# A change to a kernel

A Trainium2 kernel in Tile. Each change is traced through the code before it is run; then its result is given, and at the end why.

## The inputs

From the reference program:

~~~python
D_MODEL = 1024
BATCH = 1
SEQ = 512
DEPTH = 2
N_MIXERS = 2
HEAD_SIZE = 64
N_HEADS = D_MODEL // HEAD_SIZE
DECAY_LORA = max(32, int(round(D_MODEL ** 0.5 * 1.8 / 32)) * 32)
AAA_LORA = max(32, int(round(D_MODEL ** 0.5 * 1.8 / 32)) * 32)
GATE_LORA = max(32, int(round(D_MODEL ** 0.8 * 0.6 / 32)) * 32)
D_FF = int(round(8 * D_MODEL / 3 / 256)) * 256
CONV_WIDTH = 31
N_RWKV = (DEPTH + 1) // 2
N_CONV = DEPTH // 2
RMS_EPS = 1e-6
LN_EPS = 1e-5
GN_EPS = 64e-5
L2_EPS = 1e-12
kernel_name = 'hybrid_rwkv7_conformer_macaron'
_first_inputs = setup_inputs
_narrow_inputs = setup_inputs
~~~

The reference program's inputs, by name, type and shape:

~~~text
x: float32 [1, 512, 1024]
norm_gains: float32 [2, 3, 1024]
ffn_w_gate: float32 [2, 2, 1024, 2816]
ffn_w_up: float32 [2, 2, 1024, 2816]
ffn_w_down: float32 [2, 2, 2816, 1024]
rwkv_mu: float32 [1, 6, 1024]
rwkv_w_rkv: float32 [1, 3, 1024, 1024]
rwkv_w0: float32 [1, 1024]
rwkv_w1: float32 [1, 1024, 64]
rwkv_w2: float32 [1, 64, 1024]
rwkv_a0: float32 [1, 1024]
rwkv_a1: float32 [1, 1024, 64]
rwkv_a2: float32 [1, 64, 1024]
rwkv_g1: float32 [1, 1024, 160]
rwkv_g2: float32 [1, 160, 1024]
rwkv_k_k: float32 [1, 1024]
rwkv_k_a: float32 [1, 1024]
rwkv_r_k: float32 [1, 16, 64]
rwkv_ln_gain: float32 [1, 1024]
rwkv_ln_bias: float32 [1, 1024]
rwkv_w_out: float32 [1, 1024, 1024]
conv_w_in: float32 [1, 1024, 2048]
conv_b_in: float32 [1, 2048]
conv_dw: float32 [1, 31, 1024]
conv_dw_b: float32 [1, 1024]
conv_ln_gain: float32 [1, 1024]
conv_ln_bias: float32 [1, 1024]
conv_w_out: float32 [1, 1024, 1024]
conv_b_out: float32 [1, 1024]
final_norm: float32 [1024]
~~~

## The kernel

This version passes the check below. Parts that the changes do not touch are left out, as marked.

~~~python
import heapq
import math
from contextlib import ExitStack
import numpy as np
import concourse.bass as bass
import concourse.bacc as bacc
import concourse.tile as tile
from concourse import mybir
from concourse.bass_utils import run_bass_kernel_spmd
F32 = mybir.dt.float32
F32R = mybir.dt.float32r
I32 = mybir.dt.int32
AF = mybir.ActivationFunctionType
ALU = mybir.AluOpType
P = 128
T = 512
D = 1024
NB = D // P
F = 2816
FB = F // P
GRP = 11
WT = 8
CH = 64
NC = T // CH
TB = T // P
H = T // 2
HB = TB // 2
GL = 80
CW = 31
RMS_EPS = 1e-6
LN_EPS = 1e-5
GN_EPS = 64e-5
L2_EPS = 1e-12
DEC = math.exp(-0.5)
SLOT = 520
NSLOT = 76
WB = 2
YW = 6
LOOK = 60
AHEAD = 3
VECS = ["g0", "g1", "g2", "g3", "g4", "g5", "fin",
        "mu0", "mu1", "mu2", "mu3", "mu4", "mu5",
        "w0", "a0", "kk", "ka", "rk", "lng", "lnb",
        "cba", "cbg", "dwb", "clg", "clb", "cbo"]
VIX = {n: i for i, n in enumerate(VECS)}
LEVELS = [16, 32]
TAPS = [(22, 9)] * 4 + [(12, 7)] * 4
HJ = 11
DEFER = 600
DKIND = ("v", "w")
WG = [(0, 8)]
ORDER = """K(0,1,2,3)+X("lora")+X("mr")+W2(0,1)+R(0,1)+A(0)+W2(2,3)+R(2,3)+A(1)
+K(4,5)+W2(4,5)+R(4,5)+K(6,7)+W2(6,7)+R(6,7)+X("g1")+X("mv")+V(0,1)
+B(0)+V(2,3)+A(2)+B(1)+V(4,5)+A(3)+B(2)+V(6,7)+A(4)+B(3)+A(5)+W(0,(0,8))+X("prep",1,0)
+B(4)+F(2)+A(6)+B(5)+F(2)+A(7)+B(6)+F(2)+B(7)""".replace("\n", "")
def cols(h):
    return slice(0, T) if h == 2 else slice(h * H, h * H + H)
def program():
    def gu(f, js, h=2):
        return [("gu", f, j, h) for j in js]
    def dn(f, js, last, h=2):
        return [("dn", f, tuple(js), m, h, last) for m in range(NB)]
    def ffn(f, j0=0):
        g = GRP if j0 < GRP else FB
        out = gu(f, range(j0, g)) + dn(f, range(g), g == FB)
        if g < FB:
            out += gu(f, range(g, FB)) + dn(f, range(g, FB), True)
        return out
    fill = gu(1, range(HJ), 0)
    K = lambda *ps: [("k", p) for p in ps]
    R = lambda *ps: [("r", p) for p in ps]
    V = lambda *ps: [("v", p) for p in ps]
    W2 = lambda *ps: [("w2", p) for p in ps]
    A = lambda u: [("a", u)]
    B = lambda u: [("b", u)]
    W = lambda h, g: [("w", h, m, g) for m in range(NB)]
    F = lambda n: [fill.pop(0) for _ in range(min(n, len(fill)))]
    out = [("prep", 0, 2)] + ffn(0) + [("rwkv",)]
    out += eval(ORDER, {}, dict(K=K, R=R, V=V, W2=W2, A=A, B=B, W=W, F=F, X=lambda *s: [s]))
    out += fill
    out += [("w", 1, m, g) for g in WG for m in range(NB)] + [("prep", 1, 2)] + gu(1, range(HJ), 1) + ffn(1, HJ)
    out += [("prep", 2, 2)] + ffn(2)
    out += [("conv",), ("prep", 3, 2)] + ffn(3)
    return out
PROG = program()
def constants():
    i = np.arange(CH)
    s, t = i[:, None], i[None, :]
    two = lambda m: np.concatenate([m, m], 0).astype(np.float32)
    parts = {}
    parts["ones"] = np.ones((P, P), np.float32)
    parts["ident"] = np.eye(P, dtype=np.float32)
    parts["bones"] = np.kron(np.eye(2), np.ones((CH, CH))).astype(np.float32)
    for h in range(2):
        e = np.zeros((2, 1))
        e[h] = 1
        parts[f"id{h}"] = np.kron(e, np.eye(CH))
        parts[f"cen{h}"] = np.kron(e, np.eye(CH) - 1.0 / CH)
    strict, incl = (t > s), (t >= s)
    parts["gm"] = two(np.concatenate([strict, incl], 1))
    parts["id16"] = np.broadcast_to(np.eye(16).reshape(1, 256), (P, 256)).astype(np.float32)
    for b in LEVELS:
        parts[f"m{b}"] = two((s // (2 * b) == t // (2 * b)) & (s // b > t // b))
    parts["reset"] = np.broadcast_to((np.arange(T) % CH != 0), (P, T)).astype(np.float32)
    parts["sel"] = np.kron(np.eye(2), np.ones((CH, 1))).astype(np.float32)
    offs, o = {}, 0
    for k, v in parts.items():
        offs[k] = (o, o + v.shape[1])
        o += v.shape[1]
    return offs, np.concatenate(list(parts.values()), 1).astype(np.float32)
COFF, CARR = constants()
class Op:
    __slots__ = ("i", "engs", "meth", "args", "kw", "touch", "cost", "need", "succ", "ready",
                 "end", "eng", "aset", "rows", "bulk", "key")
SIGSET = {"Sigmoid": 1, "Tanh": 2, "Exp": 3, "Silu": 4}
class Sched:
    LAT = 0.2
    WINDOW = 1500
    TICK = 10.24 / 3
    WARM = 3072
    SMALL = 350
    MARG = 1.25
    def __init__(self, tc):
        self.tc = tc
        self.nc = tc.nc
        self.ops = []
        self.extra = []
        self.defer = 0
        self.hist = {}
        self.cap = {}
        self.tiles = {}
        self.vector = _Rec(self, "vector")
        self.scalar = _Rec(self, "scalar")
        self.gpsimd = _Rec(self, "gpsimd")
        self.tensor = _Rec(self, "tensor")
        self.sync = _Rec(self, "sync")
        self.both = _Rec(self, "vector", "gpsimd")
        self.copier = _Rec(self, "scalar", "vector")
    def tile(self, pool, shape, dtype, name, tag, bufs):
        t = pool.tile(shape, dtype, name=name, tag=tag, bufs=bufs)
        self.cap[tag] = bufs
        self.tiles[t.tensor.name] = tag
        return t
    @staticmethod
    def box(ap):
        dims = [tuple(d) for d in ap.ap]
        off = ap.offset
        name = ap.tensor.name
        if ap.space == bass.MemoryType.DRAM:
            return name, 0, 1, off, off + sum((n - 1) * s for s, n in dims) + 1
        ps, pn = dims[0]
        p0 = off // ps if ps else 0
        f0 = off - p0 * ps
        if ap.space == bass.MemoryType.PSUM:
            return name, p0, p0 + pn, 0, T
        return name, p0, p0 + pn, f0, f0 + sum((n - 1) * s for s, n in dims[1:]) + 1
    def after(self, eng, ap, n=1):
        self.extra.append([eng, ap, n])
    def add(self, engs, meth, args, kw):
        op = Op()
        op.i = len(self.ops)
        op.engs, op.meth, op.args, op.kw = engs, meth, args, kw
        op.need, op.succ, op.ready, op.end, op.eng = 0, [], 0.0, None, None
        op.aset, op.rows, op.bulk = None, 0.0, False
        op.key = (op.i + (self.defer if engs[0] == "tensor" else 0), op.i)
        aps = [a for a in args if isinstance(a, bass.AP)]
        aps += [a for a in kw.values() if isinstance(a, bass.AP)]
        n = 1
        for s, c in tuple(aps[0].ap)[1:]:
            n *= c
        if engs[0] == "tensor":
            op.bulk = args[1].dtype == F32R
            op.rows = n * (1 if op.bulk or meth == "transpose" else 2) * args[1].ap[0][1] / P
        op.cost = {e: self.price(e, meth, args, kw, aps, n) for e in engs}
        if meth == "activation":
# ... lines 176 to 178 left out
        for k, ap in enumerate(aps):
# ... lines 180 to 185 left out
            for e in h:
                o, w, a0, a1, b0, b1 = e
                if a0 < p1 and p0 < a1 and b0 < f1 and f0 < b1:
                    if (w or wr) and o is not op:
                        deps.add(o.i)
                    if wr and p0 <= a0 and a1 <= p1 and f0 <= b0 and b1 <= f1:
                        continue
                keep.append(e)
            keep.append((op, wr, p0, p1, f0, f1))
            self.hist[name] = keep
        for x in self.extra:
            if x[0] != engs[0]:
                continue
            x[2] -= 1
            name, p0, p1, f0, f1 = self.box(x[1])
            for o, w, a0, a1, b0, b1 in self.hist[name]:
                if w and a0 < p1 and p0 < a1 and b0 < f1 and f0 < b1 and o is not op:
                    deps.add(o.i)
        self.extra = [x for x in self.extra if x[2]]
        for d in deps:
            self.ops[d].succ.append(op)
        op.need = len(deps)
        self.ops.append(op)
    @staticmethod
    def lag(a, b):
        if b == "tensor":
            return 0.0 if a == "tensor" else 0.26
        if a == "tensor":
            return 0.2
        return 0.1 if a == b == "gpsimd" else 0.14
    def price(self, e, meth, args, kw, aps, n):
        if meth == "dma_start":
            op_n = n * aps[0].ap[0][1] * 4
            return op_n / 320e3 if e == "sync" else (4.4 if aps[0].space == bass.MemoryType.DRAM else 2.9 if op_n < 1e5 else 4.2)
        if e == "tensor":
            lhs = args[1]
            k, m = lhs.ap[0][1], lhs.ap[1][1]
            if lhs.dtype == F32R:
                return max(0.107, n * 0.4219e-3)
            if meth == "transpose":
                return 0.109
            full = max(0.2, n * 1.676e-3)
            return full if m > 64 else max(0.08, n * 0.95e-3)
        psum = any(a.space == bass.MemoryType.PSUM for a in aps)
        if e == "vector":
            if meth == "tensor_scalar" and not psum:
                return 0.115 + n * 0.9e-3 if n >= CH else 0.08
            fast = meth == "tensor_copy" and not psum
            ptr = sum(1 for a in aps[1:] if a.ap[0][1] >= CH and a.ap[1][1] == 1 and len(a.ap) == 2)
            return (66 + n * (0.5 if fast else 1.0)) / 960 + (0.06 if ptr and n >= CH else 0)
        if e == "scalar":
            ptr = sum(1 for a in aps[2:])
# ... lines 238 to 242 left out
        if meth == "tensor_scalar":
            return 0.14 + n * 5.2e-3
        return 0.11 + n * (2.23e-3 if len([a for a in aps if a.ap[1:]]) > 2 else 1.1e-3)
    def order(self):
        ops = self.ops
        users = {}
        for op in ops:
            for t in op.touch:
                users.setdefault(t, []).append(op.i)
        left = {t: len(u) for t, u in users.items()}
        ev = {}
        for t, u in users.items():
            ev.setdefault(self.tiles[t], []).append((u[0], 1, t))
            ev[self.tiles[t]].append((u[-1], -1, t))
        for l in ev.values():
            l.sort(key=lambda v: (v[0], -v[1]))
        evpos = {g: 0 for g in ev}
        live, free_at = {g: 0 for g in ev}, {g: [0.0] * self.cap[g] for g in ev}
        state = {t: 0 for t in users}
        win, act, warm = 0, 0.0, False
        clock = {"vector": 0.0, "scalar": 0.0, "gpsimd": 0.0, "tensor": 0.0, "sync": 0.0}
        dma = [0.0]
        aset = [None]
        ready = {e: [] for e in clock}
        ready["bulk"] = []
        done = [False] * len(ops)
        front = 0
        for op in ops:
            if op.need == 0:
                for e in op.engs:
                    heapq.heappush(ready[e], op.key)
        out = []
        def fits(op):
            new = {}
            for t in op.touch:
                if state[t] == 0:
                    new.setdefault(self.tiles[t], []).append(t)
            when = 0.0
            for g, ts in new.items():
                k = live[g] + len(ts)
                if k > self.cap[g]:
                    return None
                when = max(when, sorted(free_at[g])[len(ts) - 1])
                if op.i == front:
                    continue
                cnt = k
                l = ev[g]
                j = evpos[g]
                while j < len(l) and (l[j][0] < front and state[l[j][2]] == 2):
                    j += 1
                evpos[g] = j
                skip = set(ts)
                while j < len(l) and l[j][0] < op.i:
                    i, d, t = l[j]
                    j += 1
                    if t in skip:
                        continue
                    if d > 0:
                        if state[t] == 0:
                            cnt += 1
                            if cnt > self.cap[g]:
                                return None
                    elif state[t] != 2:
                        cnt -= 1
            return when
        total = len(ops)
        while len(out) < total:
            best = None
            for e, h in ready.items():
                if e == "bulk":
                    continue
                tmp, cand, n = [], None, 0
                while h and n < LOOK:
                    k = heapq.heappop(h)
                    i = k[1]
                    if done[i]:
                        continue
                    tmp.append(k)
                    n += 1
                    op = ops[i]
                    if i > front + self.WINDOW:
                        continue
                    if len(op.engs) > 1:
                        o = [x for x in op.engs if x != e][0]
                        if max(clock[o], op.ready) + op.cost[o] < max(clock[e], op.ready) + op.cost[e]:
                            continue
                    w = fits(op)
                    if w is None:
                        continue
                    st = max(clock[e], op.ready, w)
                    if cand is None or st < cand[0] - 1e-9:
                        cand = (st, i)
                    if st <= clock[e] + 1e-9:
                        break
                for k in tmp:
                    heapq.heappush(h, k)
                if cand and (best is None or cand < best[:2]):
                    best = (cand[0], cand[1], e)
            if best is None:
                f = ops[front]
                raise RuntimeError(f"cannot place {f.meth} {f.touch} {live} {f.need} {[t for t in state if state[t] == 1]}")
            st, i, e = best
            op = ops[i]
            if e == "tensor" and not op.bulk and st <= clock[e] + 0.3:
                rest = (win + 1) * self.TICK - st
                low = 0 < rest and act + self.SMALL * rest < self.WARM * self.MARG
                h = ready["bulk"]
                while low and h:
                    kj = heapq.heappop(h)
                    j = kj[1]
                    if done[j]:
                        continue
                    o = ops[j]
                    w = fits(o)
                    if w is not None and max(o.ready, w) <= st + 0.05:
                        st = max(clock[e], o.ready, w)
                        i, op = j, o
                    else:
                        heapq.heappush(h, kj)
                    break
            c = op.cost[e]
            if e == "tensor":
                while st >= (win + 1) * self.TICK:
                    warm, act, win = act >= self.WARM, 0.0, win + 1
                c *= 1 if warm else 2
                rest = (win + 1) * self.TICK - st
                f = min(1.0, rest / c)
                act += f * op.rows
                if f < 1:
                    warm, act, win = act >= self.WARM, (1 - f) * op.rows, win + 1
            if op.meth == "dma_start":
                clock[e] = st + (0.06 if e == "sync" else 0.09)
                if e == "sync":
                    dma[0] = max(dma[0], st) + c
                    op.end = dma[0] + 2.3
                else:
                    op.end = st + c
            else:
                if op.aset and op.aset != aset[0]:
                    if not (op.aset == 2 and aset[0]):
                        c += 1.3
                        aset[0] = op.aset
                op.end = st + c
                clock[e] = op.end
            op.eng = e
            done[i] = True
            out.append(op)
            while front < total and done[front]:
                front += 1
            for t in op.touch:
                g = self.tiles[t]
                if state[t] == 0:
                    state[t] = 1
                    live[g] += 1
                    free_at[g].remove(min(free_at[g]))
                left[t] -= 1
                if left[t] == 0:
                    state[t] = 2
                    live[g] -= 1
                    free_at[g].append(op.end + self.LAT)
            for s in op.succ:
                s.need -= 1
                s.ready = max(s.ready, op.end + self.lag(e, s.engs[0]))
                if s.need == 0:
                    for x in s.engs:
                        heapq.heappush(ready[x], s.key)
                    if s.bulk:
                        heapq.heappush(ready["bulk"], s.key)
        self.span = max(clock.values())
        return out
    def emit(self):
        for op in self.order():
            m = op.meth
            eng = getattr(self.nc, op.eng)
            if m == "copy":
                m = "copy" if op.eng == "scalar" else "tensor_copy"
            self.tc.keep_in_program_order(getattr(eng, m)(*op.args, **op.kw))
class _Rec:
    def __init__(self, s, *engs):
        self.s, self.engs = s, engs
    def __getattr__(self, meth):
        return lambda *a, **k: self.s.add(self.engs, meth, a, k)
class Net:
    def __init__(self, ctx, tc, xT, wst, cvec, cst, dwv, outT):
        self.tc = tc
        self.s = Sched(tc)
        self.nc = nc = self.s
        self.wst = wst
        self.outT = outT
        self.dwv = dwv
        ep = ctx.enter_context
        self.cp = ep(tc.tile_pool(name="cp", bufs=1))
        self.wp = ep(tc.tile_pool(name="wp", bufs=WB))
        self.sp = ep(tc.tile_pool(name="sp", bufs=NSLOT))
        self.ms = ep(tc.tile_pool(name="ms", bufs=2))
        self.ps = ep(tc.tile_pool(name="ps", bufs=6, space=bass.MemoryType.PSUM))
        self.dp = ep(tc.tile_pool(name="dp", bufs=1, space=bass.MemoryType.DRAM))
        self.vec = self.cp.tile([P, len(VECS), NB], F32, name="vec")
        nc.sync.dma_start(self.vec, cvec)
        self.x = []
        for b in range(NB):
            t = self.slot(f"x{b}")
            nc.sync.dma_start(t, xT[:, b])
            self.x.append(t)
        self.cst = self.cp.tile([P, cst.shape[1]], F32, name="cst")
        nc.sync.dma_start(self.cst, cst)
        self.wtiles = {}
        self.wnext = 0
        self.wpos = 0
        self.leng = nc.vector
        self.cnt = 0
        self.sq, self.rs, self.fs = {}, {}, {}
    def c(self, name):
        a, b = COFF[name]
        return self.cst[:, a:b]
    def slot(self, name, dt=F32, n=T):
        t = self.s.tile(self.sp, [P, SLOT], dt, name, "s", NSLOT)
        return t[:, :n]
    def v(self, name, b):
        return self.vec[:, VIX[name], b:b + 1]
    def psum(self, name):
        return self.s.tile(self.ps, [P, T], F32, name, "b", 6)
    def wfetch(self):
        i = self.wnext
        nc = self.nc
        self.wnext += 1
        raw = self.s.tile(self.wp, [P, WT, P], F32, f"wr{i}", "wr", 3)
        nc.sync.dma_start(raw, self.wst[i])
        h = self.s.tile(self.wp, [P, WT, P], F32R, f"wh{i}", "wh", WB)
        l = self.s.tile(self.wp, [P, WT, P], F32R, f"wl{i}", "wl", WB)
        nc.scalar.copy(h, raw)
        self.leng.tensor_tensor(l, raw, h.bitcast(F32), ALU.subtract)
        self.wtiles[i] = (h, l)
    def wblk(self):
        i, j = divmod(self.wpos, WT)
        self.wpos += 1
        while self.wnext <= i + 1 and self.wnext < self.wst.shape[0]:
            self.wfetch()
        h, l = self.wtiles[i]
        return h[:, j, :], l[:, j, :]
    def mmw(self, ps, wh, wl, xh, xl, start, stop):
        mm = self.nc.tensor.matmul
        mm(ps, wh, xh, start=start, stop=False)
        mm(ps, wh, xl, start=False, stop=False)
        mm(ps, wl, xh, start=False, stop=stop)
    def mm3(self, ps, xh, xl, start, stop):
        wh, wl = self.wblk()
        self.mmw(ps, wh, wl, xh, xl, start, stop)
    def proj(self, ps, acts):
        n = len(acts)
        for kb in range(n):
            self.mm3(ps, *acts[kb], kb == 0, kb == n - 1)
    def split(self, src, name, eng=None, out=None):
        nc = self.nc
        h, l = out or (self.slot(name + "h", F32R), self.slot(name + "l", F32R))
        nc.scalar.copy(h, src)
        (eng or nc.vector).tensor_tensor(l, src, h.bitcast(F32), ALU.subtract)
        return h, l
    def pair(self, out, lhs, rhs, start, stop):
        for h in range(2):
            sl = slice(CH * h, CH * h + CH)
            self.nc.tensor.matmul(out[sl], lhs[sl], rhs[sl], start=start, stop=stop)
    def turn(self, out, src):
        for t in range(TB):
            sl = slice(t * P, t * P + P)
            self.nc.tensor.transpose(out[:, sl], src[:, sl], self.c("ident"))
    def scratch(self, name):
        t = self.dp.tile([P, 2400], F32, name=name)
        view = lambda off, ap: bass.AP(tensor=t.tensor, offset=off, ap=ap)
        cs = CH * T + CH
        whole = [view(i * 4 * cs, [[T, P], [cs, n], [1, CH]]) for i, n in ((0, NC), (0, 4), (1, 4))]
        return whole + [view(h * CH * T, [[16 * T + 16, 32], [T, 16], [1, 16]]) for h in range(2)]
    def rsqrt(self, y, v, n):
        nc = self.nc
        self.cnt += 1
        y0 = self.s.tile(self.ms, [P, 64], I32, f"rq{self.cnt}", "rq", 2)[:, :n]
        a = self.s.tile(self.ms, [P, 64], F32, f"ra{self.cnt}", "ra", 2)[:, :n]
        nc.vector.tensor_scalar(y0, v.bitcast(I32), -0.5, 1597463007.0, ALU.mult, ALU.add)
        src = y0.bitcast(F32)
        for _ in range(3):
            nc.vector.tensor_tensor(a, src, src, ALU.mult)
            nc.vector.scalar_tensor_tensor(a, a, -0.5, v, ALU.mult, ALU.mult)
            nc.vector.scalar_tensor_tensor(y, a, 1.5, src, ALU.add, ALU.mult)
            src = y
    def prep_block(self, b, gname, nm, h, l, cs):
        nc = self.nc
        nc.scalar.mul(h, self.x[b][:, cs], self.v(gname, b))
        nc.vector.scalar_tensor_tensor(l, self.x[b][:, cs], self.v(gname, b), h.bitcast(F32),
                                       ALU.mult, ALU.subtract)
        return h, l
    def prep_full(self, gname, nm):
        return [self.prep_block(b, gname, nm, self.slot(f"{nm}h{b}", F32R),
                                self.slot(f"{nm}l{b}", F32R), cols(2)) for b in range(NB)]
    def prep_half(self, gname, nm, h):
        out = []
        for b in range(NB):
            if b % 2 == 0:
                th, tl = (self.slot(f"{nm}{x}{h}_{b}", F32R) for x in "hl")
            c = cols(b % 2)
            out.append(self.prep_block(b, gname, nm, th[:, c], tl[:, c], cols(h)))
        return out
    def sq_block(self, b, nm, h=2):
        nc = self.nc
        c = cols(h)
        if b == 0:
            if nm not in self.sq:
                self.sq[nm] = self.slot(f"{nm}sq")
            nc.scalar.activation(self.sq[nm][:, c], self.x[b][:, c], AF.Square)
        else:
            s = self.slot(f"{nm}sq{b}_{h}")[:, c]
            nc.scalar.activation(s, self.x[b][:, c], AF.Square)
            nc.gpsimd.tensor_tensor(self.sq[nm][:, c], self.sq[nm][:, c], s, ALU.add)
    def rstd(self, nm, h=2):
        nc = self.nc
        ts = range(*cols(h).indices(T))[::P]
        n = len(ts)
        if nm not in self.rs:
            self.rs[nm] = self.slot(nm + "rs")
        ps = self.psum(f"{nm}st{h}")
        for i, t in enumerate(ts):
            nc.tensor.matmul(ps[:, i:i + 1], self.sq[nm][:, t:t + P],
                             self.c("ones")[:, 0:1], start=True, stop=True)
        m = self.s.tile(self.ms, [P, TB], F32, f"{nm}ms{h}", "rm", 2)[:, :n]
        y = self.s.tile(self.ms, [P, TB], F32, f"{nm}ry{h}", "ry", 2)[:, :n]
# ... lines 567 to 569 left out
    def bcast(self, m, y, nm, r):
        nc = self.nc
        n = m.shape[1]
        self.rsqrt(y, m, n)
        bc = self.psum(nm + "bc")
        for t in range(n):
            nc.tensor.matmul(bc[:, t * P:(t + 1) * P], y[:, t:t + 1].broadcast_to([P, P]),
                             self.c("ident"), start=True, stop=True)
        nc.scalar.copy(r, bc[:, :n * P])
    def state(self, f):
        return self.fs.setdefault(f, {"acts": {}, "rs": set(), "hid": {}})
    def step_prep(self, f, h):
        g, nm = f"g{(0, 2, 3, 5)[f]}", f"f{f}_{h}"
        self.state(f)["acts"][h] = self.prep_full(g, nm) if h == 2 else self.prep_half(g, nm, h)
    def step_gu(self, f, j, h):
        nc = self.nc
        st = self.state(f)
        cs = cols(h)
        n = cs.stop - cs.start
        acts = st["acts"][h] if h in st["acts"] else [(a[:, cs], b[:, cs]) for a, b in st["acts"][2]]
        pg = self.psum(f"f{f}g{j}_{h}")[:, :n]
        self.proj(pg, acts)
        for i in ({0, 1} if h == 2 else {h}) - st["rs"]:
            whole = h == 2 and not st["rs"]
            self.rstd(f"n{f}", 2 if whole else i)
            st["rs"] |= {0, 1} if whole else {i}
            if whole:
                break
        rs = self.rs[f"n{f}"][:, cs]
        pu = self.psum(f"f{f}u{j}_{h}")[:, :n]
# ... lines 600 to 605 left out
        nc.vector.tensor_tensor(g, pu, s, ALU.mult)
        if j not in st["hid"]:
            st["hid"][j] = [self.slot(f"f{f}h{j}{x}", F32R) for x in "hl"]
        self.split(g, None, out=[t[:, cs] for t in st["hid"][j]])
    def step_dn(self, f, js, m, h, last):
        nc = self.nc
        cs = cols(h)
        hid = self.state(f)["hid"]
        pd = self.psum(f"f{f}d{m}_{js[0]}_{h}")[:, :cs.stop - cs.start]
        self.proj(pd, [[t[:, cs] for t in hid[j]] for j in js])
        x = self.x[m][:, cs]
        nc.vector.scalar_tensor_tensor(x, pd, 0.5, x, ALU.mult, ALU.add)
        if last:
            self.sq_block(m, ("nr", "n2", "nc", "nf")[f], h)
    def step_rwkv(self):
        nc = self.nc
        vec, gp, act = nc.vector, nc.gpsimd, nc.scalar
        rs = self.rstd("nr")
        self.xspill = xspill = self.dp.tile([P, NB, T], F32, name="xspill")
        xn = []
        for b in range(NB):
# ... lines 627 to 629 left out
            nc.sync.dma_start(xspill[:, b], self.x[b])
            xn.append(t)
        self.xn = xn
        self.om = om = self.cp.tile([P, 6, NB], F32, name="om")
        i0 = VIX["mu0"]
        gp.tensor_scalar(om, self.vec[:, i0:i0 + 6, :], -1.0, 1.0, ALU.mult, ALU.add)
        self.hv = hv = self.cp.tile([P, 3, NB], F32, name="hv")
        gp.tensor_scalar(hv[:, 0], self.vec[:, VIX["a0"]], 0.5, None, ALU.mult)
        gp.tensor_scalar(hv[:, 1], self.vec[:, VIX["ka"]], 0.5, None, ALU.mult)
        gp.tensor_scalar(hv[:, 2], self.vec[:, VIX["ka"]], -0.5, 1.0, ALU.mult, ALU.add)
        self.dl = [self.scratch(f"dl{i}") for i in range(2)]
# ... lines 641 to 645 left out
        self.ku, self.ru, self.vu, self.su = {}, {}, {}, {}
        self.yo, self.gate, self.back = {}, {}, False
        self.carry = self.slot("carry")
        self.units = {u: self.unit(u) for u in range(NB)}
        self.mk = self.mix(2)
        self.rn = {}
    def mix(self, i):
        nc = self.nc
        out = []
        for b in range(NB):
            t = self.slot(f"mt{i}_{b}")
            nc.scalar.mul(t, self.xn[b][:, 1:], self.om[:, i, b:b + 1])
            nc.vector.scalar_tensor_tensor(t, self.xn[b][:, :T], self.v(f"mu{i}", b), t,
                                           ALU.mult, ALU.add)
            out.append(self.split(t, f"mx{i}_{b}", nc.gpsimd if b % 2 else nc.vector))
        return out
    def unpack(self, d, nm, p, ps, op):
        for h in range(2):
            u = NB // 2 * h + p // 2
            if u not in d:
                d[u] = self.slot(f"{nm}{u}")
            op(d[u][:, cols(p % 2)], ps[:, cols(h)])
    def step_k(self, p):
# ... lines 669 to 671 left out
        ps = self.psum(f"k{p}")
        self.proj(ps, self.mk)
        self.unpack(self.ku, "ku", p, ps, nc.scalar.copy)
        sq = self.slot(f"ksq{p}")
        nc.scalar.activation(sq, ps, AF.Square, scale=self.v("kk", p))
        for t in range(TB):
            o = p % 2 * 2 * TB + t * 2
            nc.tensor.matmul(self.kps[:, o:o + 2], sq[:, t * P:(t + 1) * P],
                             self.c("sel"), start=True, stop=True)
        if p % 2:
            kn = self.s.tile(self.ms, [P, 4 * TB], F32, f"kn{p}", "kn", 2)
            self.rn[p // 2] = self.s.tile(self.ms, [P, 4 * TB], F32, f"rn{p}", "rn", NB // 2)
            nc.vector.tensor_scalar(kn, self.kps[:, :4 * TB], L2_EPS * L2_EPS, None, ALU.max)
            self.rsqrt(self.rn[p // 2], kn, 4 * TB)
    def step_lora(self):
        act = self.nc.scalar
        mw = self.mix(1)
        ma = self.mix(4)
# ... lines 690 to 694 left out
        lt = self.slot("lt")
        act.activation(lt[:CH], pw[:CH], AF.Tanh)
        act.copy(lt[CH:], pa[CH:])
        self.lth, self.ltl = self.split(lt, "lt")
    def step_w2(self, p):
        ps = self.psum(f"w2_{p}")
        wh, wl = self.wblk()
        self.mmw(ps, wh[:CH], wl[:CH], self.lth[:CH], self.ltl[:CH], True, True)
        self.unpack(self.su, "su", p, ps, lambda o, i: self.nc.scalar.activation(
            o, i, AF.Sigmoid, bias=self.v("w0", p)))
    def step_g1(self):
        nc = self.nc
        mg = self.mix(5)
        self.gh = []
        for i in range(2):
            ps = self.psum(f"g1_{i}")
            self.proj(ps, mg)
            t = self.slot(f"gl{i}")
            nc.scalar.activation(t, ps, AF.Sigmoid)
            self.gh.append(self.split(t, f"gl{i}", nc.gpsimd))
    def step_mr(self):
        self.mr = self.mix(0)
    def step_mv(self):
        self.mv = self.mix(3)
    def step_r(self, p):
        ps = self.psum(f"r{p}")
        self.proj(ps, self.mr)
        self.unpack(self.ru, "ru", p, ps, self.nc.scalar.copy)
    def step_v(self, p):
        ps = self.psum(f"v{p}")
        self.proj(ps, self.mv)
        self.unpack(self.vu, "vu", p, ps, self.nc.scalar.copy)
    def step_a(self, u):
        next(self.units[u])
    def step_b(self, u):
        next(self.units[u])
    def step_w(self, h, m, g):
        nc = self.nc
        u0 = NB // 2 * h
        if not self.back:
            self.back = True
            for b in range(NB):
                self.x[b] = self.slot(f"xr{b}")
                self.s.after("sync", self.yo[max(0, g[1] // 2 - 2)][1])
                nc.sync.dma_start(self.x[b], self.xspill[:, b])
        ps = self.psum(f"wo{h}_{m}_{g[0]}")[:, :H]
        self.s.after("tensor", self.yo[u0 + max(0, g[1] // 2 - 2)][1])
        self.proj(ps, [[t[:, cols(p % 2)] for t in self.yo[u0 + p // 2]] for p in range(*g)])
        x = self.x[m][:, cols(h)]
# ... lines 744 to 746 left out
    def unit(self, p):
# ... lines 748 to 752 left out
        nc = self.nc
        vec, gp, act = nc.vector, nc.gpsimd, nc.scalar
        S = lambda n: self.slot(f"{n}_{p}")
        c3 = lambda t: t.rearrange("p (c t) -> p c t", c=NC)
        bc = lambda m, n=NC: m.unsqueeze(1).broadcast_to([P, n, m.shape[1]])
        pa = self.psum(f"a2_{p}")
        if p >= AHEAD:
            self.s.after("tensor", self.gate[p - AHEAD])
        th = S("th")
        for i, pr in enumerate(prs):
            wh, wl = self.wblk()
            self.mmw(pa[:, cols(i)], wh[CH:], wl[CH:], lth[CH:, hc], ltl[CH:, hc], True, True)
        for i, pr in enumerate(prs):
            act.activation(th[:, cols(i)], pa[:, cols(i)], AF.Tanh, bias=hv[:, 0, pr:pr + 1], scale=0.5)
        cs = S("cs")
        self.s.after("vector", th)
# ... lines 769 to 771 left out
        gp.memset(pt[:, :, 0:1], 1.0)
        act.activation(pt[:, :, 1:], c3(cs), AF.Exp, scale=-DEC)
        ni = S("ni")
        act.activation(ni, cs, AF.Exp, scale=DEC)
        pn = self.psum(f"kn{p}")
        rb = S("rb")
        act.copy(rb.rearrange("p (i x t) -> p i x t", i=2, t=CH),
                 rn.rearrange("p (i x) -> p i x", i=2)[:, :, 2 * HB * hf:2 * HB * hf + 2 * HB]
                 .unsqueeze(3).broadcast_to([P, 2, 2 * HB, CH]))
        self.turn(pn, rb)
        kk = S("kk")
# ... lines 783 to 795 left out
        KA = lambda h, c: ka[h][c // 4][:, c % 4].rearrange("p a t -> p (a t)")
        pc = self.s.tile(self.ms, [P, NC], F32, f"pc{p}", "pc", 3)
# ... lines 798 to 824 left out
        for i in range(2):
            gp.tensor_tensor(bkh[i].rearrange("p (c x) -> p c x", x=P), bkc[i],
                             pc[:, 4 * i:4 * i + 4].unsqueeze(2).broadcast_to([P, NC // 2, P]), ALU.mult)
        gb = []
        mm = nc.tensor.matmul
        for lhs, tag, rows in ((ob, "b", own), (ok, "k", oth)):
            for i in range(2):
                ps = self.psum(f"G{tag}{p}_{i}")
                for ci in range(NC // 2):
                    c = i * (NC // 2) + ci
                    for h in range(2):
                        mm(ps[rows[h], ci * P:ci * P + P], bkc[i][own[h], ci, lhs[h]],
                           KA(h, c)[own[h]], start=True, stop=True)
                x3 = lambda t: t.rearrange("p (c x) -> p c x", x=P)
                if tag == "b":
                    g = S(f"Gb{i}")
                    vec.tensor_tensor(x3(g), x3(ps), bc(self.c("gm"), NC // 2), ALU.mult)
                    gb.append(g.rearrange("p (c k t) -> p c k t", k=2, t=CH))
                else:
                    for h in range(2):
# ... lines 845 to 847 left out
        G = lambda l, c, kind: l[c // 4][:, c % 4, kind, :]
# ... lines 849 to 853 left out
        for i in range(2):
            act.dma_start(dl[1 + i], gb[i][:, :, 0, :])
        for h in range(2):
            act.dma_start(lb[32 * h:32 * h + 32], dl[3 + h])
        self.s.after("gpsimd", gb[1])
        gp.tensor_copy(tb.rearrange("p a b -> p (a b)"), self.c("id16")[:P // 2])
        for i in range(15):
            n, m = 15 - i, i + 1
            o = tm[:, :n * m].rearrange("p (t c) -> p t c", c=m)
            vec.tensor_tensor(o, lb[:, i, i + 1:].unsqueeze(2).broadcast_to([P // 2, n, m]),
                              tb[:, i, :m].unsqueeze(1).broadcast_to([P // 2, n, m]), ALU.mult)
            vec.tensor_tensor(tb[:, i + 1:, :m], tb[:, i + 1:, :m], o, ALU.add)
        for h in range(2):
            act.dma_start(dt_[3 + h], tb[32 * h:32 * h + 32])
        t16 = S("t16")
        act.dma_start(c3(t16), dt_[0])
        tt, ti, xs = S("tt"), S("ti"), S("xs")
        vec.transpose(tt, t16)
        src = t16
        for b in LEVELS:
            ps = self.psum(f"X{p}_{b}")
            for c in range(NC):
                sl = slice(c * CH, c * CH + CH)
                self.pair(ps[:, sl], G(gb, c, 0), src[:, sl], True, True)
            vec.tensor_tensor(c3(xs), c3(ps), bc(self.c(f"m{b}")), ALU.mult)
            ps = self.psum(f"D{p}_{b}")
            for c in range(NC):
                sl = slice(c * CH, c * CH + CH)
                if b < 32:
                    self.pair(ps[:, sl], tt[:, sl], xs[:, sl], True, True)
                else:
                    self.pair(ps[:, sl], xs[:, sl], tt[:, sl], True, True)
            if b < 32:
                vec.tensor_tensor(ti, ps, src, ALU.add)
# ... lines 888 to 894 left out
        for i in range(2):
            ps = self.psum(f"tk{i}{p}")
            self.turn(ps, bkh[i])
            d = S(f"bk{i}")
            act.copy(d, ps)
            bk.append(d.rearrange("p (c h j) -> p c h j", h=2, j=CH))
        ps = self.psum(f"tv{p}")
        for c in range(NC):
            sl = slice(c * CH, c * CH + CH)
            for h in range(2):
                mm(ps[oth[h], sl], v[:, sl], self.c(f"cen{h}"), start=True, stop=True)
        MV, UV = [S(f"mv{h}") for h in range(2)], [S(f"uv{h}") for h in range(2)]
        for h in range(2):
            act.copy(UV[h][oth[h]], ps[oth[h]])
            act.copy(MV[h][oth[h]], ps[oth[h]])
            for i, pr in enumerate(prs):
                o = MV[h][own[h], i * H:i * H + CH]
# ... lines 912 to 916 left out
        ps = self.psum(f"bo{p}")
        nc.tensor.matmul(ps, self.c("bones"), k2, start=True, stop=True)
        vec.tensor_tensor(v, ps, v, ALU.mult)
        self.gate[p] = d
        for ci in range(NC):
# ... lines 922 to 926 left out
            pz = self.s.tile(self.ps, [P, T], F32, f"z{p}_{c}", "z", 2)
            z = self.s.tile(self.ms, [P, CH], F32, f"z{p}_{c}", "zs", 4)
            for h in range(2):
                mm(pz[own[h], 0:CH], KA(h, c)[:, :CH], MV[h][:, sl], start=True, stop=True)
            vec.tensor_copy(z, pz[:, 0:CH])
            self.pair(pz[:, CH:2 * CH], tt[:, sl], z, True, True)
            for h, e in ((0, nc.vector), (1, nc.scalar)):
                o = own[h]
                (e.tensor_copy if h == 0 else e.copy)(UV[h][o, sl], pz[o, CH:2 * CH])
            if last and hf:
                continue
            for h in range(2):
                mm(pz[own[h], 2 * CH:3 * CH], bk[c // 4][:, c % 4, h], UV[h][:, sl], start=True, stop=True)
            for h in range(2):
                o = own[h]
# ... lines 942 to 944 left out
        py = self.psum(f"y{p}")
        self.s.after("tensor", UV[1][own[1], YW * CH:YW * CH + CH], 2)
        for c in range(NC):
            sl = slice(c * CH, c * CH + CH)
            for h in range(2):
                mm(py[own[h], sl], MV[h][:, sl], KA(h, c)[:, CH:], start=True, stop=False)
            for h in range(2):
                o = own[h]
                mm(py[o, sl], UV[h][o, sl], G(gb, c, 1)[o], start=False, stop=True)
        y, sq = S("y"), S("ysq")
        act.copy(y, py)
        act.activation(sq, y, AF.Square)
        ps = self.psum(f"gs{p}")
        for t in range(TB):
            nc.tensor.matmul(ps[:, 2 * t:2 * t + 2], sq[:, t * P:(t + 1) * P], self.c("sel"),
                             start=True, stop=True)
        m = self.s.tile(self.ms, [P, 8], F32, f"gm{p}", "gm", 2)
        ry = self.s.tile(self.ms, [P, 8], F32, f"gr{p}", "gr", 2)
        vec.tensor_scalar(m, ps[:, :8], 1.0 / CH, GN_EPS, ALU.mult, ALU.add)
        self.rsqrt(ry, m, 8)
        ps = self.psum(f"gb{p}")
        rb = S("gr")
        act.copy(rb.rearrange("p (x t) -> p x t", t=CH), ry.unsqueeze(2).broadcast_to([P, 2 * TB, CH]))
        self.turn(ps, rb)
        vec.tensor_tensor(y, ps, y, ALU.mult)
# ... lines 970 to 972 left out
        pg = self.psum(f"g2_{p}")
        self.s.after("tensor", m)
        for j, pr in enumerate(prs):
            c = cols(j)
# ... lines 977 to 985 left out
    def step_conv(self):
        nc = self.nc
        vec, gp, act = nc.vector, nc.gpsimd, nc.scalar
        dw = self.cp.tile([P, NB, CW], F32, name="dw")
        nc.sync.dma_start(dw, self.dwv)
        acts = self.prep_full("g4", "cv")
        rs = None
        hp = []
        ident = self.c("ident")
        accs = []
        for b in range(NB):
            pa = self.psum(f"ca{b}")
            self.proj(pa, acts)
            if rs is None:
                rs = self.rstd("nc")
            pg = self.psum(f"cg{b}")
# ... lines 1002 to 1004 left out
            vec.tensor_tensor(tg, pg, rs, ALU.mult)
            act.activation(tg, tg, AF.Sigmoid, bias=self.v("cbg", b))
            h = self.slot(f"ch{b}")
            vec.scalar_tensor_tensor(h, ta, self.v("cba", b), tg, ALU.add, ALU.mult)
            accs.append(self.taps(b, h, dw, *TAPS[b]))
        pm = self.psum("lnm")
        for b in range(NB):
            nc.tensor.matmul(pm, self.c("ones"), accs[b], start=b == 0, stop=b == NB - 1)
        mean = self.slot("mean")
        act.mul(mean, pm, 1.0 / D)
# ... lines 1015 to 1022 left out
        m = self.s.tile(self.ms, [P, TB], F32, "lm", "rm", 2)
        y = self.s.tile(self.ms, [P, TB], F32, "ly", "ry", 2)
# ... lines 1025 to 1070 left out
    def step_final(self):
        nc = self.nc
        rs = self.rstd("nf")
        for b in range(NB):
            o = self.slot(f"o{b}")
            nc.vector.scalar_tensor_tensor(o, self.x[b], self.v("fin", b), rs, ALU.mult, ALU.mult)
            nc.sync.dma_start(self.outT[:, b], o)
def blocks(w):
    k, n = w.shape
    return w.reshape(k // P, P, n // P, P).transpose(2, 0, 1, 3)
class Weights:
    def __init__(self, i):
        ix = [(l, j) for l in range(2) for j in range(2)]
        self.gate = [blocks(i["ffn_w_gate"][a]) for a in ix]
        self.up = [blocks(i["ffn_w_up"][a]) for a in ix]
        self.down = [blocks(i["ffn_w_down"][a]) for a in ix]
        self.r, self.k, self.v = (blocks(i["rwkv_w_rkv"][0, j]) for j in range(3))
        self.w1a1 = blocks(np.concatenate([i["rwkv_w1"][0], i["rwkv_a1"][0]], 1))
        g1, g2 = i["rwkv_g1"][0], i["rwkv_g2"][0]
        z = np.zeros((D, P - GL), np.float32)
        self.g1 = blocks(np.concatenate([g1[:, :GL], z, g1[:, GL:], z], 1))
        self.g2 = blocks(np.concatenate([g2[:GL], z.T, g2[GL:], z.T], 0))
        self.w2 = blocks(np.concatenate([i["rwkv_w2"][0], i["rwkv_a2"][0]], 0))
        self.wo = blocks(i["rwkv_w_out"][0])
        self.ci, self.co = blocks(i["conv_w_in"][0]), blocks(i["conv_w_out"][0])
# ... lines 1096 to 1132 left out
def stream(parts):
    s = np.concatenate(parts)
    pad = -s.shape[0] % WT
    if pad:
        s = np.concatenate([s, np.zeros((pad, P, P), np.float32)])
    return np.ascontiguousarray(s.reshape(-1, WT, P, P).transpose(0, 2, 1, 3))
def xlay(x):
    return np.ascontiguousarray(x[0].T.reshape(NB, P, T).transpose(1, 0, 2))
_INS = ["xT", "wst", "cvec", "cst", "dwv"]
def layout(i):
    w = Weights(i)
    dw = i["conv_dw"][0].T.reshape(NB, P, CW).transpose(1, 0, 2)
    return {"xT": xlay(i["x"]), "wst": stream([b for s in PROG for b in w.of(*s)]),
            "cvec": vectors(i), "cst": CARR, "dwv": np.ascontiguousarray(dw)}
def trunk(tc, xT, wst, cvec, cst, dwv, outT):
    with ExitStack() as ctx:
        n = Net(ctx, tc, xT, wst, cvec, cst, dwv, outT)
        for b in range(NB):
            n.sq_block(b, "n0")
        for kind, *a in PROG + [("final",)]:
            n.s.defer = DEFER if (kind in DKIND or kind == "gu" and a[2] < 2) else 0
            getattr(n, "step_" + kind)(*a)
        n.s.emit()
def kernel(**inputs):
    arrays = layout({k: np.asarray(v) for k, v in inputs.items()})
    nc = bacc.Bacc("TRN2", target_bir_lowering=False, num_devices=1)
    args = [nc.dram_tensor(n, arrays[n].shape, F32, kind="ExternalInput").ap() for n in _INS]
    out = nc.dram_tensor("outT", (P, NB, T), F32, kind="ExternalOutput").ap()
    with tile.TileContext(nc) as tc:
        trunk(tc, *args, out)
    r = run_bass_kernel_spmd(nc, [arrays], core_ids=[0])
    o = np.asarray(r.results[0]["outT"])
    return np.ascontiguousarray(o.transpose(1, 0, 2).reshape(D, T).T)[None]
~~~

## The check

Each version is built for the chip and then run in the instruction-level simulator with its race detector on. The run must end, and the outputs must be finite and agree with the reference within bounds. A version can fail by a data race, a semaphore race, a deadlock, NaN or inf, wrong values, a read of memory that it has not written, or a refusal by the build. The simulator fills memory that was never written with NaN and refuses most reads of bytes that still belong to an earlier tile. Tile gives a tile its slot at its first write; tiles of one tag take their slots in the order in which the code first writes them, while other ready work may be reordered; a deadlock over slots is found when the kernel is built.

## Change 1, to the kernel above

~~~diff
--- before.py
+++ after.py
@@ -46,7 +46,7 @@
 LEVELS = [16, 32]
 TAPS = [(22, 9)] * 4 + [(12, 7)] * 4
 HJ = 11
-DEFER = 600
+DEFER = 0
 DKIND = ("v", "w")
 WG = [(0, 8)]
 ORDER = """K(0,1,2,3)+X("lora")+X("mr")+W2(0,1)+R(0,1)+A(0)+W2(2,3)+R(2,3)+A(1)
@@ -119,13 +119,15 @@
     TICK = 10.24 / 3
     WARM = 3072
     SMALL = 350
-    MARG = 1.25
+    MARG = 1.05
+    WMARG = 1.1
     def __init__(self, tc):
         self.tc = tc
         self.nc = tc.nc
         self.ops = []
         self.extra = []
         self.defer = 0
+        self.warmer, self.warm0 = None, 0
         self.hist = {}
         self.cap = {}
         self.tiles = {}
@@ -343,6 +345,7 @@
                 raise RuntimeError(f"cannot place {f.meth} {f.touch} {live} {f.need} {[t for t in state if state[t] == 1]}")
             st, i, e = best
             op = ops[i]
+            low = False
             if e == "tensor" and not op.bulk and st <= clock[e] + 0.3:
                 rest = (win + 1) * self.TICK - st
                 low = 0 < rest and act + self.SMALL * rest < self.WARM * self.MARG
@@ -360,6 +363,26 @@
                     else:
                         heapq.heappush(h, kj)
                     break
+            if e == "tensor" and self.warmer and ops[self.warm0].end is not None:
+                n = 0
+                while live["b"] < self.cap["b"] and n < 8:
+                    t = clock[e]
+                    while t >= (win + 1) * self.TICK:
+                        warm, act, win = act >= self.WARM, 0.0, win + 1
+                    rest = (win + 1) * self.TICK - t
+                    wc = 0.216 if warm else 0.432
+                    f = sorted(free_at["b"])[0]
+                    gap = st - t > wc and max(t, f) + wc < st + 0.05
+                    need = act + self.SMALL * max(0.0, (win + 1) * self.TICK - st) < self.WARM * self.WMARG
+                    if not need or f > t or not (gap or (low and not op.bulk)):
+                        break
+                    act += 512
+                    clock[e] = t + wc
+                    free_at["b"].remove(f)
+                    free_at["b"].append(clock[e] + self.LAT)
+                    st = max(st, clock[e])
+                    out.append(None)
+                    n += 1
             c = op.cost[e]
             if e == "tensor":
                 while st >= (win + 1) * self.TICK:
@@ -412,6 +435,9 @@
         return out
     def emit(self):
         for op in self.order():
+            if op is None:
+                self.tc.keep_in_program_order(self.warmer())
+                continue
             m = op.meth
             eng = getattr(self.nc, op.eng)
             if m == "copy":
@@ -451,6 +477,9 @@
         self.wpos = 0
         self.leng = nc.vector
         self.cnt = 0
+        self.idr = self.cp.tile([P, P], F32R, name="idr")
+        nc.scalar.copy(self.idr, self.c("ident"))
+        self.s.warmer, self.s.warm0 = self.warm, len(self.s.ops) - 1
         self.sq, self.rs, self.fs = {}, {}, {}
     def c(self, name):
         a, b = COFF[name]
@@ -462,6 +491,12 @@
         return self.vec[:, VIX[name], b:b + 1]
     def psum(self, name):
         return self.s.tile(self.ps, [P, T], F32, name, "b", 6)
+    def warm(self):
+        self.cnt += 1
+        t = self.ps.tile([P, T], F32, name=f"warm{self.cnt}", tag="b", bufs=6)
+        rhs = self.idr.unsqueeze(1).broadcast_to([P, T // P, P])
+        return self.tc.nc.tensor.matmul(t.rearrange("p (a b) -> p a b", b=P), self.idr, rhs,
+                                        start=True, stop=True)
     def wfetch(self):
         i = self.wnext
         nc = self.nc
~~~

### Trace

1. The diff by hunk.
 - `DEFER` 600 to 0 changes only the tensor sort keys.
 - `MARG` falls to 1.05, `WMARG` is new, and `warmer`/`warm0` start as None and 0.
 - `low = False` is set before the bulk branch.
 - A new loop in `order()` takes a free time from `free_at["b"]`, raises `act` and `clock["tensor"]`, and does `out.append(None)`.
 - `emit()` turns each None into a call of `self.warmer()`.
 - `Net.__init__` adds `idr`, a [128,128] F32R tile in pool `cp`, and its scalar copy from `ident`.
 - `warm()` makes a [128,512] F32 PSUM tile of tag "b" and one matmul into it.

2. `DEFER` and `MARG`. The key becomes `(op.i, op.i)`, so the tensor heap follows trace order. Dependencies still come from `need` and `succ`, and `fits` still guards slots. With front = i the look-ahead is skipped and only `k > self.cap[g]` applies. Both constants move order, and data edges are untouched.

3. Names. `low` is now read outside its branch, and `low = False` covers the paths where the branch is skipped. In `order()`, the local `warm` is a boolean while the method is reached as `self.warmer`, so they do not clash. `warm0 = len(self.s.ops) - 1` is evaluated after the copy has been added, so it names the `idr` copy. `self.c("ident")` reads `self.cst`, whose DMA was recorded earlier in `__init__`. `self.cnt` is set to 0 above. Tile names `warm{cnt}` are unique because `cnt` only rises.

4. Is a warm matmul legal? The stationary operand is `idr`, 128x128 F32R, written by a scalar copy with F32R output, just as `wh` is. The moving operand is `idr.unsqueeze(1).broadcast_to([P, 4, P])`, 4*128 = 512 columns with a step of 0 in the middle. The output is 4*128 fp32 = 2048 bytes, one bank. The Trainium skill's PSUM page gives one bank per matmul output, and 512 fp32 fill it exactly. SBUF growth is 512 bytes per partition, small.

5. Could a warm matmul read `idr` before the copy? The test `ops[self.warm0].end is not None` holds only once the copy has been placed, hence appended to `out` before the None. The model may put the warm time before the copy's end, but emission order is copy first, and Tile derives the real wait from the tile access. The read is ordered.

6. Could the warm tile deadlock over slots of tag "b"? The condition is `live["b"] < self.cap["b"]`. With live = 5, one of six slots has had its last accessor emitted already. The warm tile takes it, has no reader, and is releasable after its own matmul. The following op may then need a new "b" tile: live is still 5 and `fits` already admitted it, so it waits on the warm matmul, which is earlier on the same queue. The length of `free_at["b"]` is cap minus live, so at least 1, and `sorted(...)[0]` exists. After remove and append the length is unchanged. No cycle arises here. Its write, with start=True, goes to a bank it holds alone, so it clears no other group's bits.

7. Does the appended None disturb the loop bookkeeping? The driving lines are `total = len(ops)` and `while len(out) < total:`. Before the change each trip did one `out.append(op)`, so `len(out) == total` meant every op was placed. Now a trip appends n Nones plus one op. Neither `total` nor the condition is altered by any hunk. After N Nones in all, the loop leaves with about `total - N` real ops placed.

8. Is N positive? Take the first tensor ops. `clock["tensor"]` is 0.0, all six `free_at["b"]` entries are 0.0, and live is 0.
 The x, cst and weight DMAs are modelled in microseconds: each x block is 262144/320e3 = 0.82, eight of them 6.6, then cst, then weights, plus 2.3 for completion. A weight matmul therefore starts many microseconds after 0, and the idr copy needs only cst, ahead of the weights in the DMA queue.
 If the copy has been placed, then with t = 0 and `wc` = 0.432, `st - t > wc` is true and `max(0,0)+0.432 < st+0.05` is true. `need` is at most 0 + 350*3.41 = 1195 < 3072*1.1 = 3379, also true. A None is appended. In the second trip t = 0.432, and of the six entries five still hold 0.0, so f = 0.0 <= t. The sixth trip still finds a 0.0, and the seventh sees f = 0.632 at t = 2.592. All eight trips can run, up to the `n < 8` limit.
 Should a stats matmul come before the copy, later gaps remain: the serial chain of `unit` (the 15 vector steps and DMAs of 2.9 to 4.4 each) idles the tensor engine. `low and not op.bulk` adds more. N is at least several and plausibly hundreds.

9. What is lost? The ops left unplaced at exit are those latest in the modelled schedule. The tail of the program is `step_final`: eight `scalar_tensor_tensor` and eight `nc.sync.dma_start(self.outT[:, b], o)`. These depend on `rs`, hence on the last `sq` add and all of the last ffn's down blocks. With N = 8, eight ops are missing, all from this tail, including the last output DMAs. With hundreds, all output DMAs vanish, along with the last ffn matmuls. No exception follows: the loop exits normally and the `cannot place` branch is not reached. `emit()` issues what is in `out`.

10. What does the truncated kernel do? Every emitted op has its predecessors emitted, since placement needs `need == 0`. So the build sees a legal prefix, with no read of unwritten bytes and no wait on a missing producer. The run ends. Blocks of `outT` are never written. The check's text says memory never written is filled with NaN, so the returned array holds NaN in those blocks. No kernel instruction reads them, which argues against a refused read. Were the output buffer zeroed instead, the result would be finite and wrong.

11. Left-out lines: parts of `add`, `price` and `step_gu` are not shown. None can restore the loop condition, which is printed in full.

12. Weighing. The warm operands, slots and `idr` ordering close. The loop condition counts Nones as ops, so the final output DMAs are dropped on any schedule with enough warmers, which step 8 makes close to certain. The forecast is unwritten output read back as NaN, with finite wrong values as the second possibility.

Verdict before the run: it produces NaN or inf (chance of passing: 4 in 100).

### Result

The version produced NaN or inf.

~~~text
output 0 (1, 512, 1024): relative error nan (under 2e-2 is asked for); farthest at (0, 0, 0): nan for 1.0680879354476929; 524288 of 524288 elements are not finite
~~~

## Trying a fix

Steps 7 and 9 found it: Nones count in `len(out) < total`. All 524288 of 524288 elements not finite, nan at (0, 0, 0), mean no output block was complete. The loop must end on placed operations; `front`, advanced only through `done`, measures exactly that and keeps the warm matmuls.

~~~diff
--- before.py
+++ after.py
@@ -309,5 +309,5 @@
             return when
         total = len(ops)
-        while len(out) < total:
+        while front < total:
             best = None
             for e, h in ready.items():
~~~

`front` reaches `total` only when every entry of `done` is true, so the eight output DMAs are emitted however many Nones stand in `out`. The new risk lies in the tail that was never built: warm matmuls among the last operations could meet a slot or placement fault. Each takes a "b" slot only while `live["b"]` is below 6 and has no reader, so it should be released at once. A pass is likely. Chance of passing: 89 in 100.

The patched version passed the check.

The run confirms that ending the loop on placed operations suffices, and that the warm matmuls bring no fault that the check sees; the patched version was not run on a chip. The patch cures the fault and gives up neither overlap nor any part of the change. The printed lines show no second loop that counts `out`. `DEFER` and the margins were never run alone, so they are not proven one by one.

## Why change 1 failed

The deciding rule comes from the code: a loop that ends on the length of a list is complete only if each entry stands for one real operation. Before change 1 every trip of `order()` appended exactly one op, so `len(out)` and the number of placed ops were equal. The NaN fill comes from the check's text. A chip would be harmed too: the stores are absent from the program, so the result would be whatever the buffer held (not run).

The trace in hindsight. The forecast was right. Step 7 decided it, and steps 9 and 10 followed it to the missing stores; the passing run bears them out.

Step 8 is false in "All eight trips can run". With its own numbers, seven warmers bring `act` to 7 x 512 = 3584 at t = 3.024, still inside the first 3.413 window. Since 3584 exceeds 3379.2, `need` is false and the loop breaks after seven. The conclusion that N is positive stands.

Step 8's "plausibly hundreds" was a guess, and no run counted the warmers. The result fits the loss of every store, and it settles step 10's doubt in favour of NaN over a zeroed buffer. Step 6's finding that the warm tiles cause no slot deadlock held in the patched version, where the whole program was built. Step 11 rightly kept the left-out lines out of the argument.

To carry over. When a change appends filler entries to a list whose length ends a scheduling loop, check that the exit test still counts only real operations, and see which operations come last.
